# A change to a kernel

A Trainium2 kernel in raw Bass for eight cores. Each change is traced through the code before it is run; then its result is given, and at the end why.

## The inputs

From the reference program:

~~~python
D_MODEL = 1024
BATCH = 16
SEQ = 256
DEPTH = 4
DEC_BATCH = 4
DEC_SEQ = 1024
PAST_LEN = 256
GRID_W = 64
Q_BLOCK = 128
HA = 4
DA = 64
HB = 8
KVB = 2
DB = 64
HC = 8
DC = 64
NA_ROWS = 8
NA_COLS = 16
D_FF = 4 * D_MODEL
N_BRANCH = 3
ROPE_BASE = 10000.0
EPS = 1e-6
NEG = -1e30
QA = 2 * HA * DA
KA = 2 * HA * DA
VA = HA * 2 * DA
QB = HB * DB
KB = KVB * DB
VB = KVB * DB
QC = HC * DC
KC = HC * DC
VC = HC * DC
D_IN = QA + KA + VA + QB + KB + VB + QC + KC + VC + N_BRANCH * D_MODEL
SPLIT_IDX = (QA, QA + KA, QA + KA + VA, QA + KA + VA + QB, QA + KA + VA + QB + KB,
             QA + KA + VA + QB + KB + VB, QA + KA + VA + QB + KB + VB + QC,
             QA + KA + VA + QB + KB + VB + QC + KC, QA + KA + VA + QB + KB + VB + QC + KC + VC)
OUT_A = HA * 2 * DA
OUT_B = HB * DB
OUT_C = HC * DC
def setup_inputs(seed: int = 0) -> dict:
    key = jax.random.key(seed)
    ks = jax.random.split(key, 32)
    f32 = jnp.float32
    def nrm(k, shape, scale):
        return jax.random.normal(k, shape, f32) * scale
    L = PAST_LEN
    return {
        "x_prompt": nrm(ks[0], (BATCH, SEQ, D_MODEL), 1.0),
        "x_sample": nrm(ks[1], (DEC_BATCH, DEC_SEQ, D_MODEL), 1.0),
        "c": nrm(ks[2], (DEC_BATCH, D_MODEL), 1.0),
        "cache_a_k": nrm(ks[3], (DEC_BATCH, DEPTH, L, 2 * HA, DA), 1.0),
        "cache_a_v": nrm(ks[4], (DEC_BATCH, DEPTH, L, HA, 2 * DA), 1.0),
        "cache_b_k": nrm(ks[5], (DEC_BATCH, DEPTH, L, KVB, DB), 1.0),
        "cache_b_v": nrm(ks[6], (DEC_BATCH, DEPTH, L, KVB, DB), 1.0),
        "cache_c_k": nrm(ks[7], (DEC_BATCH, DEPTH, L, HC, DC), 1.0),
        "cache_c_v": nrm(ks[8], (DEC_BATCH, DEPTH, L, HC, DC), 1.0),
        "c_ctx": nrm(ks[9], (D_MODEL,), 1.0),
        "w_mod": nrm(ks[10], (DEPTH, D_MODEL, 6 * D_MODEL), D_MODEL ** -0.5),
        "b_mod": nrm(ks[11], (DEPTH, 6 * D_MODEL), 0.02),
        "g_norm1": 1.0 + nrm(ks[12], (DEPTH, D_MODEL), 0.1),
        "g_norm2": 1.0 + nrm(ks[13], (DEPTH, D_MODEL), 0.1),
        "w_in": nrm(ks[14], (DEPTH, D_MODEL, D_IN), D_MODEL ** -0.5),
        "b_gate": nrm(ks[15], (DEPTH, N_BRANCH * D_MODEL), 0.02),
        "lambda_qk": nrm(ks[16], (DEPTH, 4, DA), 0.1),
        "g_subln": 1.0 + nrm(ks[17], (DEPTH, 2 * DA), 0.1),
        "g_qnorm": 1.0 + nrm(ks[18], (DEPTH, DB), 0.1),
        "g_knorm": 1.0 + nrm(ks[19], (DEPTH, DB), 0.1),
        "rel_bias": nrm(ks[20], (DEPTH, HC, 2 * NA_ROWS - 1, 2 * NA_COLS - 1), 0.1),
        "w_branch_a": nrm(ks[21], (DEPTH, OUT_A, D_MODEL), OUT_A ** -0.5),
        "w_branch_b": nrm(ks[22], (DEPTH, OUT_B, D_MODEL), OUT_B ** -0.5),
        "w_branch_c": nrm(ks[23], (DEPTH, OUT_C, D_MODEL), OUT_C ** -0.5),
        "w_out": nrm(ks[24], (DEPTH, D_MODEL, D_MODEL), D_MODEL ** -0.5),
        "w_ff1": nrm(ks[25], (DEPTH, D_MODEL, D_FF), D_MODEL ** -0.5),
        "w_ff2": nrm(ks[26], (DEPTH, D_FF, D_MODEL), D_FF ** -0.5),
        "g_final": 1.0 + nrm(ks[27], (D_MODEL,), 0.1),
    }
~~~

## The kernel

This version passes the check below. Parts that the changes do not touch are left out, as marked.

~~~python
import itertools
import math
from collections import namedtuple
from contextlib import ExitStack
import numpy as np
import concourse.bass as bass
import concourse.mybir as mybir
from concourse.bass_utils import run_bass_kernel_spmd
F32 = mybir.dt.float32
BF16 = mybir.dt.bfloat16
AF = mybir.ActivationFunctionType
ALU = mybir.AluOpType
# ... lines 13 to 22 left out
NSTG = 3
WSLOT = 4096
C_QA, C_KA, C_VA, C_QB, C_KB, C_VB, C_QC, C_KC, C_VC, C_G = 0, 512, 1024, 1536, 2048, 2176, 2304, 2816, 3328, 3840
_SM = {}
_off = 0
for _n, _w in (("cvec", 8), ("bmod", 4 * 48), ("gn1", 32), ("gn2", 32), ("gfin", 8), ("bgate", 4 * 24),
               ("gsub", 4), ("gq", 4), ("gk", 4), ("mb", 20)):
    _SM[_n] = (_off, _w)
    _off += _w
# ... lines 32 to 36 left out
EC_AT = {(0, 0): (0, 0), (0, 1): (640, 0), (1, 0): (0, 0), (1, 1): (896, 4)}
NP = 5
LAG = 3
CTXW = {"A": (0, 4, 512), "B": (512, 1, 128), "C": (640, 4, 512)}
# ... lines 41 to 44 left out
        self.sem = es.enter_context(nc.semaphore(name))
# ... lines 46 to 48 left out
    def done(self, *key):
        self.count += 1
        self.table[key] = self.count
        return 1
    def at(self, *key):
        return self.known[key] if self.known else 1
def proj_items():
    a = [("A", "v", t, 0) for t in range(4)]
    for i, (d, j) in enumerate((("k", 0), ("k", 2), ("q", 0), ("q", 2))):
        a += [("A", d, j, 0), ("A", d, j + 1, 0), ("A", "v", 4 + i, 0), ("B", "q", i, 0)]
    a += [("A", "k", 0, 1), ("A", "k", 1, 1), ("B", "q", 0, 1), ("A", "k", 2, 1), ("A", "k", 3, 1), ("B", "q", 1, 1),
          ("B", "k", 0, 0), ("A", "q", 0, 1), ("A", "q", 1, 1), ("B", "k", 0, 1), ("A", "q", 2, 1), ("A", "q", 3, 1),
          ("B", "q", 2, 1), ("B", "q", 3, 1), ("B", "v", 0, 0), ("B", "v", 1, 0)]
# ... lines 62 to 67 stand in the diff
OORD = [(c, h) for h in range(2) for c in range(8)]
FORD = [(j, h) for h in range(2) for j in range(8)] + [(j, h) for j in range(8, 32) for h in range(2)]
EORD = [(c, h) for c in range(4) for h in range(2)] + [(c, h) for h in range(2) for c in range(4, 8)]
XORD = [(k, h) for k in range(8) for h in range(2)]
def norm_order(l, w):
    return OORD if w else EORD if l else XORD
def merge_order():
    return [(c, h, br) for cg in range(4) for br in range(3) for c in (2 * cg, 2 * cg + 1) for h in range(2)]
def dense_order():
    out = []
    for l in range(DEPTH):
        out += [("P", l) + t for t in PROJ["AB"]]
# ... lines 80 to 86 left out
DENSE_NO = {n: i for i, n in enumerate(DENSE)}
def weight_blocks():
    out = []
    def mod(l, b):
        out.append((("mod", l, b), ("M", l, b)))
    for b in range(4):
        mod(0, b)
    for l in range(DEPTH):
        out.append((("v", l, "A"), ("P", l, "A", "v", 7, 0)))
        out.append((("k", l, "A"), ("P", l, "A", "k", 3, 1)))
        out.append((("q", l, "B"), ("P", l, "B", "q", 3, 1)))
        out.append((("q", l, "A"), ("P", l, "A", "q", 3, 1)))
        out.append((("kv", l, "B"), ("P", l, "B", "v", 1, 0)))
# ... lines 100 to 102 left out
        out.append((("k", l, "C"), ("P", l, "C", "k", 3, 1)))
        out.append((("q", l, "C"), ("P", l, "C", "q", 3, 1)))
        out.append((("v", l, "C"), ("P", l, "C", "v", 7, 0)))
        for cg in range(4):
            for br in range(3):
                out.append((("g", l, cg, br), ("B", l, 2 * cg + 1, 1, br)))
        for cb in range(2):
            out.append((("o", l, cb), ("O", l, cb * 4 + 3, 1)))
        for b in range(8):
            out.append((("f", l, b), ("F", l, 4 * b + 3, 1)))
# ... lines 113 to 116 left out
        for c in range(8):
            out.append((("e", l, c), ("E", l, c, 1)))
# ... lines 119 to 123 left out
WNO = {b: i for i, (b, _) in enumerate(WBLK)}
Step = namedtuple("Step", "mix j qp parts col first last g")
Step.__doc__ = """Scores of one tile of Q (two heads, a half of the partitions each) with keys: 512 columns a head.
parts: (key tile, first query of the half, queries, first column of the step) each; col: the exponential's
bias; g: number of the unit (a tile of Q and a half)."""
def attention_steps(mix):
# ... lines 130 to 134 left out
    for g, (j, qp) in enumerate(units):
# ... lines 136 to 139 left out
        for hq in range(2):
            qs = 2 * qp + hq
            for ks in sorted({kt // 2 for kt in C_KT[qs]}) if mix == "C" else own:
                todo.append((((2 * ks + 1, hq * 256, 256, 0), (2 * ks, hq * 256, 256, 256)), ks * 4 + qs))
        for i, (parts, col) in enumerate(todo):
            steps.append(Step(mix, j, qp, parts, col, i == 0, i == len(todo) - 1, g))
    return steps
STEPS = attention_steps("A") + attention_steps("B") + attention_steps("C")
# ... lines 148 to 159 stand in the diff
TILE_ENDS = {i: [t for t, k in f if k == 7] for i, f in FILL.items()}
MOD_AT = {10 * g + 6: 4 + g for g in range(8)}
def build(known):
    nc = bass.Bass("TRN2", target_bir_lowering=False)
    es = ExitStack()
    with es:
        def din(name, shape):
            return nc.dram_tensor(name, list(shape), F32, kind="ExternalInput").ap()
        def dout(name, shape):
            return nc.dram_tensor(name, list(shape), F32, kind="ExternalOutput").ap()
# ... lines 170 to 189 left out
        def sb(name, shape, dt):
            return es.enter_context(nc.sbuf_tensor(name, list(shape), dt))
# ... lines 192 to 213 left out
        stage = sb("stage", [128, NSTG, 512], F32)
        rcb = sb("rcb", [128, 512], F32)
        Onb = sb("onb", [128, 2, 512], F32)
        dfb = sb("dfb", [128, 2, 512], F32)
        ps = es.enter_context(nc.psum_tensor("psall", [128, 8, 512], F32))
        def tally(name):
            t = Tally(es, nc, name, known)
            tallies.append(t)
            names.append(name)
# ... lines 223 to 234 left out
        EVA = tally("act_evicted")
# ... lines 236 to 241 left out
        EVD = tally("dve_evicted")
        T2D = tally("rot_read")
        FIN = tally("dve_tile_done")
        XND = tally("xnorm_done")
        AND = tally("attn_dve")
# ... lines 247 to 251 left out
        ONE = tally("ones_done")
        def dsem(name):
            return es.enter_context(nc.semaphore(name))
        w_a = [dsem(f"weights_a{i}") for i in range(NSLOT)]
        s_sm, s_cos, s_sin, s_lq, s_perm, s_ident = [dsem(n) for n in ("ld_sm", "ld_cos", "ld_sin", "ld_lq", "ld_perm",
                                                                     "ld_ident")]
        s_x = [dsem(f"ld_x{k}") for k in range(8)]
# ... lines 259 to 265 stand in the diff
        def KT(mix, j, c0, c1):
            o = (KBOFF if mix == "B" else KOFF) + j * 1280
            return arena[:, o + c0:o + c1]
        def Vt(mix, kt, c0, c1):
            if mix == "C" and kt >= 8:
                return dfb[:, :, :].rearrange("p a b -> p (a b)").bitcast(BF16)[:, kt % 8 * 768 + c0:kt % 8 * 768 + c1]
            o = VOFF + kt * 512 if mix == "A" else VBOFF + kt * 192 if mix == "B" else VCOFF[kt]
            return arena[:, o + c0:o + c1]
        def Vpairs(mix, kt, n):
            v = Vt(mix, kt, 0, 1)
            return bass.AP(v.tensor, v.offset, [list(v.ap[0]), [192, n], [128, 2], [1, 64]])
        def Vones(mix, kt, n):
            v = Vt(mix, kt, 64, 65)
            return bass.AP(v.tensor, v.offset, [list(v.ap[0]), [192, n], [1, 64]])
        def ECt(g, c0, c1):
            t = tf[:, g % 2 * 3:g % 2 * 3 + 3, :].rearrange("p a b -> p (a b)").bitcast(BF16)
            return t[:, c0:c1]
        def OT(c, c0, c1):
            return arena[:, OOFF + c * 1024 + c0: OOFF + c * 1024 + c1]
        def YT(c, c0, c1):
            return arena[:, c * 1024 + c0: c * 1024 + c1]
        def smc(name, a, b=None):
            o, _ = _SM[name]
            return sm[:, o + a: o + (a + 1 if b is None else b)]
        def bank(name):
# ... lines 291 to 307 stand in the diff
            n = DENSE_NO[name] - 4
            if n < 0:
# ... lines 310 to 316 stand in the diff
        def wait_weights(pe, b):
            i = WNO[b]
            pe.wait_ge(w_a[i % NSLOT], 16 * (i // NSLOT + 1))
        def pe_mod(pe, l, b, bk=7):
            wait_weights(pe, ("mod", l, b))
            wv = wpart(("mod", l, b), 0, 8, 512)
            for jj in range(4):
                j = b * 4 + jj
                for k in range(8):
                    i = pe.matmul(ps[:, bk, j:j + 1], wv[:, k, jj * 128:(jj + 1) * 128], cs[:, k:k + 1], start=k == 0,
# ... lines 327 to 333 left out
        def pe_rotate(pe, l, t):
            r = ROPES.index(t)
            name = ("P", l) + t
            if t[0] == "B":
                bs = [x for x in ROPES if x[0] == "B"]
# ... lines 339 to 341 left out
                    pe.wait_ge(LND.sem, LND.at("P", l, *bs[b - 2]))
                pe.matmul(ps[:, 6 + b % 2, :], bones[:, :], sqb[:, b % 2, :], start=True, stop=True).then_inc(
                    AUX.sem, AUX.done("bn", *name))
            pe.wait_ge(TMP.sem, TMP.at(*name))
            if r >= 2:
                pe.wait_ge(T2D.sem, T2D.at("P", l, *ROPES[r - 2]))
            pe.matmul(ps[:, 4 + r % 2, :], permb[:, :], tmpb[:, r % 2, :], start=True, stop=True).then_inc(
                AUX.sem, AUX.done("pm", *name))
        def pe_proj(pe, l):
            seen = set()
            for i, t in enumerate(PROJ["AB"]):
# ... lines 353 to 360 left out
                if dst == "v" and mix == "A":
                    for k in range(8):
                        pe.wait_ge(HTD.sem, HTD.at(l, 0, k, j // 4))
                        mm = pe.matmul(bank(name), hT[:, k, j * 128:(j + 1) * 128], wv[:, k, :], start=k == 0,
                                       stop=k == 7)
                elif dst == "v":
                    for x in range(4):
                        for k in range(8):
                            mm = pe.matmul(bank(name)[:, x * 128:(x + 1) * 128],
                                           hT[:, k, (4 * j + x) * 128:(4 * j + x + 1) * 128], wv[:, k, 128:256],
                                           start=k == 0, stop=k == 7)
                else:
                    for k in range(8):
                        mm = pe.matmul(bank(name), wv[:, k, j * 128:(j + 1) * 128], hT[:, k, h * 512:(h + 1) * 512],
# ... lines 375 to 378 left out
                if i and PROJ["AB"][i - 1][1] != "v":
                    pe_rotate(pe, l, PROJ["AB"][i - 1])
        def c_bank(t):
            return ps[:, 6 + PROJ["C"].index(t) % 2, :]
        def pe_fill(pe, l, ip):
            for t, k in FILL.get(ip, []):
                _, dst, j, h = t
                b = (dst, l, "C")
                if k == 0:
                    wait_weights(pe, b)
                    i = PROJ["C"].index(t)
                    if i >= 2:
                        pe.wait_ge(EVD.sem, EVD.at("P", l, *PROJ["C"][i - 2]))
                    elif i:
                        pe.wait_ge(AND.sem, AND.at("s", l, "A", 7))
                    else:
                        pe.wait_ge(AND.sem, AND.at("o", l, "A", 6))
# ... lines 396 to 402 left out
                    mm.then_inc(MMD.sem, MMD.done("P", l, *t))
        def pe_scores(pe, l, ip):
            st = STEPS[ip]
            if ip >= 2:
                pe.wait_ge(EXP.sem, EXP.at(l, ip - 2))
            else:
                n = DENSE_NO[("P", l) + PROJ["AB"][-1]]
# ... lines 410 to 415 left out
            if cbias:
                k1, q0, _, _ = st.parts[0]
                c0, ub = EC_AT[(st.qp, q0 // 256)]
                u0 = c0 + (6 - 2 * k1 + 8 * st.qp - ub) * 64 + q0
                if (ip - C_FIRST) % 7 == 2:
                    pe.wait_ge(s_ec[st.g % 2], 16 * (4 * l + st.g // 2 + 1))
                for x in range(2):
                    t = ECt(st.g, x * 1536 + u0, x * 1536 + u0 + 128)
                    b = bass.AP(t.tensor, t.offset, [list(t.ap[0]), [128, 2], [1, 256]])
                    pe.matmul(ps[:, 2 * (ip % 2) + x, :], identb[:, :], b, start=True, stop=False)
            for kt, q0, n, o in st.parts:
                stop = not cbias or o + n == 512
                for x in range(2):
                    p = slice(64 * x, 64 * x + 64)
                    i = pe.matmul(ps[:, 2 * (ip % 2) + x, o:o + n],
# ... lines 431 to 434 left out
        def wait_values(pe, l, st):
            if st.mix == "A":
                if st.g >= 1:
                    pe.wait_ge(AND.sem, AND.at("c", l, st.g - 1))
                if st.g >= 2:
                    pe.wait_ge(AND.sem, AND.at("s" if st.g % 2 else "o", l, "A", st.g - 2))
            elif st.mix == "B":
                pe.wait_ge(AND.sem, AND.at("x", l, st.g - 1) if st.g else AND.at("c", l, 7))
            elif st.g >= 2:
                pe.wait_ge(AND.sem, AND.at("o", l, "C", st.g - 2))
            elif st.g == 1:
                for t in PROJ["C"][-2:]:
                    pe.wait_ge(EVD.sem, EVD.at("P", l, *t))
            else:
                pe.wait_ge(AND.sem, AND.at("x", l, 7))
        def vbank(st, x):
            return 4 + x + (2 * (st.g % 2) if st.mix == "C" else 0)
        def v_and_ones(st, kt, x):
            c = 64 * x + (192 * st.j if st.mix == "C" else 0)
            return Vt(st.mix, kt, c, c + 128)
        def pe_values(pe, l, ip):
            st = STEPS[ip]
            pe.wait_ge(EXP.sem, EXP.at(l, ip))
            if st.first:
                wait_values(pe, l, st)
            for kt, q0, n, o in st.parts:
                stop = st.last and o + n == 512
                for x in range(2):
                    h = 2 * (st.j % 2) + x
                    i = pe.matmul(ps[:, vbank(st, x), q0:q0 + n],
                                  Vt("A", kt, h * 128, h * 128 + 128) if st.mix == "A" else v_and_ones(st, kt, x),
                                  pring[:, ip % NP, x, o:o + n], start=st.first, stop=stop)
# ... lines 467 to 471 left out
            for kt, q0, n, o in st.parts:
                stop = st.last and o + n == 512
                for x in range(2):
                    i = pe.matmul(ps[64 * x:64 * x + 64, 6 + st.g % 2, q0:q0 + n], ones[:, 0:64],
                                  pring[:, ip % NP, x, o:o + n], start=st.first, stop=stop)
            i.then_inc(PVD.sem, PVD.done(l, ip))
        def pe_subln(pe, l, g):
            pe.wait_ge(SQD.sem, SQD.at("sub", l, g))
            for x in range(2):
                i = pe.matmul(ps[64 * x:64 * x + 64, 7, :], ones[:, 0:64], sqb[:, g // 2 % 2 * 2 + x, :], start=True,
                              stop=True)
            i.then_inc(AUX.sem, AUX.done("sub", l, g))
        def subln_due(ip, after):
            if 0 <= ip - after < B_FIRST and STEPS[ip - after].last and STEPS[ip - after].g % 2:
                return STEPS[ip - after].g
            return None
        def pe_attention(pe, l):
            for ip in range(N_STEPS + LAG):
                if ip == 0:
                    pe.wait_ge(FIN.sem, FIN.at("P", l, "A", "q", 3, 1))
                    pe.wait_ge(KRD.sem, KRD.at("P", l, "A", "k", 3, 1))
                    pe.wait_ge(s_ck["A"], 16 * (l + 1))
                elif ip == B_FIRST:
                    pe.wait_ge(FIN.sem, FIN.at("P", l, "B", "q", 3, 1))
                    pe.wait_ge(KRD.sem, KRD.at("P", l, "B", "k", 0, 1))
                    pe.wait_ge(s_ck["B"], 16 * (l + 1))
                elif ip == C_FIRST:
                    pe.wait_ge(CKD.sem, CKD.at("P", l, "C", "q", 3, 1))
                    pe.wait_ge(s_ck["C"], 16 * (l + 1))
                if ip < N_STEPS:
                    pe_scores(pe, l, ip)
# ... lines 503 to 511 stand in the diff
                for m, first in (("A", 0), ("B", B_FIRST), ("C", C_FIRST)):
                    if ip == first + LAG:
                        for i in range(2):
                            pe.wait_ge(s_cv[m][i], 16 * (l + 1))
                pe_fill(pe, l, ip)
                for s in VALUES_AT.get(ip, []):
                    pe_values(pe, l, s)
                if subln_due(ip, 9) is not None:
                    pe_subln(pe, l, subln_due(ip, 9))
        def pe_merge(pe, l):
            for c, h, br in merge_order():
# ... lines 523 to 529 left out
                for k in range(8):
                    i = pe.matmul(bank(("G", l, c, h, br)), gv[:, k, cc * 128:(cc + 1) * 128],
# ... lines 532 to 534 left out
                if (c, h, br) == (0, 0, 2):
                    pe.wait_ge(AND.sem, AND.at("o", l, "C", 7))
                for k in range(4):
                    i = pe.matmul(bank(("B", l, c, h, br)), bv[:, k, cc * 128:(cc + 1) * 128],
                                  OT(br * 4 + k, h * 512, (h + 1) * 512), start=k == 0, stop=k == 3)
                i.then_inc(MMD.sem, MMD.done("B", l, c, h, br))
        def pe_wo(pe, l):
            for n, (c, h) in enumerate(OORD):
# ... lines 543 to 547 left out
                for k in range(8):
                    if c == 0:
                        pe.wait_ge(YRD.sem, YRD.at(l, k, h, 2))
                    i = pe.matmul(bank(("O", l, c, h)), wv[:, k, (c % 4) * 128:(c % 4 + 1) * 128],
# ... lines 552 to 555 left out
        def pe_ffn(pe, l):
            for n, (j, h) in enumerate(FORD):
# ... lines 558 to 563 left out
                for k in range(8):
                    if j == 0:
                        pe.wait_ge(HTD.sem, HTD.at(l, 1, k, h))
                    i = pe.matmul(bank(("F", l, j, h)), wv[:, k, jj * 128:(jj + 1) * 128],
# ... lines 568 to 575 left out
            for n, (c, h) in enumerate(EORD):
# ... lines 577 to 580 left out
                for j in range(32):
                    if c == 0:
                        pe.wait_ge(HRD.sem, HRD.at("F", l, j, h))
                    i = pe.matmul(bank(("E", l, c, h)), wv[:, j, :],
# ... lines 585 to 606 left out
        def act_square_x(act, l, w, n):
            k, h = norm_order(l, w)[n]
            if w == 1:
                act.wait_ge(EVD.sem, EVD.at("O", l, k, h))
            elif l:
                act.wait_ge(EVD.sem, EVD.at("E", l - 1, k, h))
            elif h == 0:
# ... lines 614 to 624 left out
            act.activation(out=r, in_=r, func=AF.Exp, scale=-0.5).then_inc(RSD.sem, RSD.done("N", l, w, h))
        def act_h(act, l, w, k, h):
            par = l % 2
            if k == 0 and h == 0:
                act.wait_ge(MTD.sem, MTD.at(l, "a2" if w else "a1"))
            act.wait_ge(XND.sem, XND.at(l, w, k, h))
            act.activation(out=hT[:, k, h * 512:(h + 1) * 512], in_=tf[:, k % 4, :], func=AF.Identity,
# ... lines 632 to 641 stand in the diff
                    eng.wait_ge(KRD.sem, KRD.at("P", *prev))
        def act_tile(act, l, t):
            mix, dst, j, h = t
            name = ("P", l) + t
            act.wait_ge(MMD.sem, MMD.at(*name))
            if dst == "v":
# ... lines 648 to 656 stand in the diff
                bs = [x for x in ROPES if x[0] == "B"]
                b = bs.index(t)
                if b >= 2:
                    act.wait_ge(AUX.sem, AUX.at("bn", "P", l, *bs[b - 2]))
                act.activation(out=sqb[:, b % 2, :], in_=bank(name), func=AF.Square).then_inc(SQD.sem, SQD.done(*name))
            if r >= 2:
                act.wait_ge(AUX.sem, AUX.at("pm", "P", l, *ROPES[r - 2]))
            act.activation(out=tmpb[:, r % 2, :], in_=bank(name), func=AF.Identity,
                           scale=1.0 if mix == "A" else smc("gq" if dst == "q" else "gk", l)).then_inc(
                TMP.sem, TMP.done(*name))
        def act_tile_rstd(act, l, t):
            name = ("P", l) + t
            s = rope_row(t)
            b = [x for x in ROPES if x[0] == "B"].index(t)
            act.wait_ge(AUX.sem, AUX.at("bn", *name))
            act.activation(out=tf[:, s + 1, :], in_=ps[:, 6 + b % 2, :], func=AF.Ln, bias=epsc[:, 0:1],
# ... lines 673 to 676 left out
        def act_tile_keys(act, l, t):
            mix, _, j, h = t
            name = ("P", l) + t
            act.wait_ge(FIN.sem, FIN.at(*name))
            act.activation(out=KT(mix, j, h * 512, (h + 1) * 512), in_=stage_of((l,) + t), func=AF.Identity).then_inc(
                KRD.sem, KRD.done(*name))
        def act_proj(act, l):
            items = PROJ["AB"]
            for i, t in enumerate(items):
# ... lines 686 to 691 left out
                if i and items[i - 1][:2] in (("B", "q"), ("B", "k")):
                    act_tile_rstd(act, l, items[i - 1])
                if i >= 2 and items[i - 2][1] == "k":
                    act_tile_keys(act, l, items[i - 2])
        def act_exp(act, l, ip):
# ... lines 697 to 699 left out
            act.activation(out=pring[:, ip % NP, :, :], in_=ps[:, 2 * (ip % 2):2 * (ip % 2) + 2, :], func=AF.Exp,
                           bias=smc("mb", STEPS[ip].col), scale=0.125).then_inc(EXP.sem, EXP.done(l, ip))
        def act_epilogue(act, l, ip):
            st = STEPS[ip]
            g = st.g
            out = ps[:, 6 + g % 2, :] if st.mix == "A" else rcb[:, :]
            if st.mix == "A":
                act.wait_ge(PVD.sem, PVD.at(l, ip))
            else:
                act.wait_ge(AND.sem, AND.at("r", l, st.mix, g))
# ... lines 710 to 712 left out
        def act_square(act, l, g):
            act.wait_ge(AND.sem, AND.at("d", l, g))
            s = g // 2 % 2 * 2
            act.activation(out=sqb[:, s:s + 2, :], in_=dfb[:, :, :], func=AF.Square).then_inc(
                SQD.sem, SQD.done("sub", l, g))
        def act_subln(act, l, g):
            act.wait_ge(AUX.sem, AUX.at("sub", l, g))
            act.activation(out=ps[:, 7, :], in_=ps[:, 7, :], func=AF.Ln, bias=epsc[:, 0:1],
                           scale=1.0 / 128).then_inc(LND.sem, LND.done("sub", l, g))
            act.wait_ge(LND.sem, LND.at("sub", l, g))
            act.activation(out=ps[:, 7, :], in_=ps[:, 7, :], func=AF.Exp, scale=-0.5).then_inc(
                RSD.sem, RSD.done("sub", l, g))
        def act_attention(act, l):
            for ip in range(N_STEPS + 4):
                if ip < N_STEPS:
                    act_exp(act, l, ip)
                for late, mixes in ((3, "A"), (4, "BC")):
                    if 0 <= ip - late < N_STEPS and STEPS[ip - late].last and STEPS[ip - late].mix in mixes:
# ... lines 731 to 735 left out
        def act_merge(act, l):
            order = merge_order()
            for n, t in enumerate(order):
                c, _, br = t
                act.wait_ge(MMD.sem, MMD.at("G", l, *t))
                if n >= 4:
                    if order[n - 4][2] == 0:
                        act.wait_ge(EVD.sem, EVD.at("B", l, *order[n - 4]))
                    else:
                        act.wait_ge(YRD.sem, YRD.at(l, *order[n - 4]))
                act.activation(out=tf[:, n % 4, :], in_=bank(("G", l) + t), func=AF.Sigmoid,
                               bias=smc("bgate", l * 24 + br * 8 + c)).then_inc(EVA.sem, EVA.done("G", l, *t))
# ... lines 748 to 755 left out
        def act_relu(act, l, n):
# ... lines 757 to 759 left out
            act.activation(out=tf[:, 4 + n % 4, :], in_=bank(("F", l) + FORD[n]), func=AF.Relu).then_inc(
                EVA.sem, EVA.done("F", l, *FORD[n]))
# ... lines 762 to 801 left out
        def dve_start(dve):
# ... lines 803 to 809 left out
            dve.tensor_scalar(out=identb[:, :], in0=identb[:, :], scalar1=8.0, scalar2=None, op0=ALU.mult).then_inc(
# ... lines 811 to 815 left out
            for l in range(DEPTH):
                lam_init = 0.8 - 0.6 * math.exp(-0.3 * l)
                b0 = l * 256
                dve.tensor_tensor(out=lsm[:, 0:64], in0=lqv[:, b0:b0 + 64], in1=lqv[:, b0 + 64:b0 + 128], op=ALU.mult)
                dve.tensor_tensor(out=lsm[:, 64:128], in0=lqv[:, b0 + 128:b0 + 192], in1=lqv[:, b0 + 192:b0 + 256],
                                  op=ALU.mult).then_inc(DVS.sem, DVS.done("prod", l))
# ... lines 822 to 830 left out
                dve.tensor_scalar(out=gsl[:, l:l + 1], in0=smc("gsub", l), scalar1=1.0 - lam_init, scalar2=None,
                                  op0=ALU.mult).then_inc(DVS.sem, DVS.done("gsl", l))
            dve.wait_ge(DVS.sem, DVS.at("gsl", DEPTH - 1))
        def dve_mod(dve, l, part):
            par = l % 2
            c0, c1 = (0, 16) if part == 0 else (16, 48)
            dve.wait_ge(MOD.sem, MOD.at(l, 11 if part else 3))
            dve.tensor_tensor(out=mT[:, par, c0:c1], in0=ps[:, 7, c0:c1], in1=smc("bmod", l * 48 + c0, l * 48 + c1),
# ... lines 839 to 841 left out
            dve.scalar_tensor_tensor(out=modA[:, par, part * 8:part * 8 + 8],
                                     in0=mT[:, par, part * 24 + 8:part * 24 + 16], scalar=1.0,
                                     in1=smc(g, l * 8, l * 8 + 8), op0=ALU.add, op1=ALU.mult).then_inc(
                MTD.sem, MTD.done(l, name))
        def dve_mod_block(dve, b):
            ip = [i for i, x in MOD_AT.items() if x == b][0]
            dve.wait_ge(MOD.sem, MOD.at(0, b))
            dve.tensor_tensor(out=mT[:, 0, 4 * b:4 * b + 4], in0=ps[:, 2 * (ip % 2), 4 * b:4 * b + 4],
                              in1=smc("bmod", 4 * b, 4 * b + 4), op=ALU.add).then_inc(MTD.sem, MTD.done(0, "block", b))
            if b == 11:
                dve.wait_ge(MTD.sem, MTD.at(0, "block", 11))
                dve.scalar_tensor_tensor(out=modA[:, 0, 8:16], in0=mT[:, 0, 32:40], scalar=1.0, in1=smc("gn2", 0, 8),
                                         op0=ALU.add, op1=ALU.mult).then_inc(MTD.sem, MTD.done(0, "a2"))
        def dve_xnorm(dve, l, w, k, h):
            if k == 0:
                dve.wait_ge(RSD.sem, RSD.at("N", l, w, h))
            if h or k >= 4:
                dve.wait_ge(HTD.sem, HTD.at(l, w, *((k - 4, h) if k >= 4 else (k + 4, 0))))
            dve.tensor_tensor(out=tf[:, k % 4, :], in0=xT[:, k, h * 512:(h + 1) * 512],
                              in1=rstd[:, h * 512:(h + 1) * 512], op=ALU.mult).then_inc(XND.sem, XND.done(l, w, k, h))
        def dve_tile(dve, l, t):
            mix, dst, j, h = t
# ... lines 864 to 877 stand in the diff
                if mix == "A":
                    i = dve.tensor_tensor(out=o, in0=bank(name), in1=cosT[:, c0:c1], op=ALU.mult)
                else:
                    i = dve.scalar_tensor_tensor(out=o, in0=bank(name), scalar=smc("gq" if dst == "q" else "gk", l),
                                                 in1=cosT[:, c0:c1], op0=ALU.mult, op1=ALU.mult)
                i.then_inc(EVD.sem, EVD.done(*name))
        def dve_tile_out(dve, l, t):
# ... lines 885 to 888 left out
            return stage_of((l,) + t)
        def dve_tile_rotated(dve, l, t):
            name = ("P", l) + t
            mix, _, _, h = t
            r = ROPES.index(t)
            a, b = tf[:, rope_row(t) + 2, :], tf[:, rope_row(t) + 3, :]
            dve.wait_ge(AUX.sem, AUX.at("pm", *name))
            dve.tensor_tensor(out=b, in0=ps[:, 4 + r % 2, :], in1=sinT[:, h * 512:(h + 1) * 512], op=ALU.mult).then_inc(
                T2D.sem, T2D.done(*name))
            dve.wait_ge(T2D.sem, T2D.at(*name))
# ... lines 899 to 901 left out
            else:
                dve.tensor_tensor(out=a, in0=a, in1=b, op=ALU.add).then_inc(T2D.sem, T2D.done("sum", *name))
        def dve_tile_scaled(dve, l, t):
            name = ("P", l) + t
            s = rope_row(t)
            dve.wait_ge(T2D.sem, T2D.at("sum", *name))
            dve.wait_ge(RSD.sem, RSD.at(*name))
            dve.tensor_tensor(out=dve_tile_out(dve, l, t), in0=tf[:, s + 2, :], in1=tf[:, s + 1, :],
                              op=ALU.mult).then_inc(FIN.sem, FIN.done(*name))
        def dve_proj(dve, l):
            items = PROJ["AB"]
# ... lines 913 to 915 left out
            for i, t in enumerate(items):
                prev = items[i - 1] if i and items[i - 1][1] != "v" else None
                if prev:
                    dve_tile_rotated(dve, l, prev)
                dve_tile(dve, l, t)
                if prev and prev[0] == "B":
                    dve_tile_scaled(dve, l, prev)
# ... lines 923 to 925 left out
        def dve_c_tile(dve, l, t):
            _, dst, j, h = t
            name = ("P", l) + t
            c0, c1 = h * 512, (h + 1) * 512
            dve.wait_ge(MMD.sem, MMD.at(*name))
            if dst == "q":
                dve.tensor_copy(out=QT("C", j, c0, c1), in_=c_bank(t)).then_inc(EVD.sem, EVD.done(*name))
                dve.wait_ge(EVD.sem, EVD.at(*name))
# ... lines 934 to 936 left out
            dve.tensor_copy(out=stage_of((l,) + t), in_=c_bank(t)).then_inc(EVD.sem, EVD.done(*name))
            dve.wait_ge(EVD.sem, EVD.at(*name))
            if dst == "k":
                i = dve.tensor_copy(out=KT("C", j, c0, c1), in_=stage_of((l,) + t))
            else:
                i = dve.tensor_copy(out=Vpairs("C", j, 4),
                                    in_=stage_of((l,) + t).rearrange("p (t x c) -> p t x c", t=4, x=2))
            i.then_inc(CKD.sem, CKD.done(*name))
        def dve_epilogue(dve, l, ip):
# ... lines 946 to 951 stand in the diff
            dve.wait_ge(RCP.sem, RCP.at(l, "A", g))
            for x in range(2):
                r = ps[64 * x:64 * x + 64, 6 + g % 2, :]
                for y in range(2):
                    p = slice(64 * y, 64 * y + 64)
                    if g % 2 == 0:
                        i = dve.tensor_tensor(out=Onb[p, x, :], in0=Onb[p, x, :], in1=r, op=ALU.mult)
                    else:
                        i = dve.scalar_tensor_tensor(out=dfb[p, x, :], in0=dfb[p, x, :], scalar=neglam[p, l:l + 1],
                                                     in1=r, op0=ALU.mult, op1=ALU.mult)
            i.then_inc(AND.sem, AND.done("o", l, "A", g))
            if g % 2 == 1:
                dve.wait_ge(AND.sem, AND.at("o", l, "A", g))
                dve.tensor_tensor(out=dfb[:, :, :], in0=dfb[:, :, :], in1=Onb[:, :, :], op=ALU.add).then_inc(
                    AND.sem, AND.done("d", l, g))
        def dve_sums(dve, l, ip):
            st = STEPS[ip]
            g = st.g
            dve.wait_ge(PVD.sem, PVD.at(l, ip))
            if g or st.mix == "C":
# ... lines 972 to 997 stand in the diff
            hp, qp = g // 4, g // 2 % 2
            for x in range(2):
                for y in range(2):
                    p = slice(64 * y, 64 * y + 64)
                    i = dve.scalar_tensor_tensor(out=OT(2 * hp + x, qp * 512, (qp + 1) * 512)[p, :], in0=dfb[p, x, :],
                                                 scalar=gsl[p, l:l + 1], in1=ps[64 * x:64 * x + 64, 7, :], op0=ALU.mult,
                                                 op1=ALU.mult)
            i.then_inc(AND.sem, AND.done("s", l, "A", g))
        def dve_attention(dve, l):
            for ip in range(N_STEPS + 5):
                if l == 0 and ip in MOD_AT:
                    dve_mod_block(dve, MOD_AT[ip])
                if 0 <= ip - 3 < N_STEPS and STEPS[ip - 3].last:
                    if STEPS[ip - 3].mix == "A":
# ... lines 1012 to 1016 left out
                if ip >= 5 and STEPS[ip - 5].last and STEPS[ip - 5].mix != "A":
# ... lines 1018 to 1020 left out
        def dve_merge(dve, l):
            for n, t in enumerate(merge_order()):
# ... lines 1023 to 1025 left out
                dve.wait_ge(EVA.sem, EVA.at("G", l, *t))
                dve.wait_ge(MMD.sem, MMD.at("B", l, *t))
                dve.tensor_tensor(out=acc if br == 0 else gate, in0=bank(("B", l) + t), in1=gate, op=ALU.mult).then_inc(
                    EVD.sem, EVD.done("B", l, *t))
                if br == 0:
                    continue
                dve.wait_ge(EVD.sem, EVD.at("B", l, *t))
# ... lines 1033 to 1038 left out
        def dve_residual(dve, l, kind, c, h):
# ... lines 1040 to 1042 left out
            dve.scalar_tensor_tensor(out=xs, in0=bank((kind, l, c, h)), scalar=mT[:, l % 2, col + c:col + c + 1], in1=xs,
                                     op0=ALU.mult, op1=ALU.add).then_inc(EVD.sem, EVD.done(kind, l, c, h))
# ... lines 1045 to 1051 left out
        def dve_hidden(dve, l, n):
            j, h = FORD[n]
            dve.wait_ge(EVA.sem, EVA.at("F", l, j, h))
            dve.tensor_tensor(out=arena[:, j * 1024 + h * 512:j * 1024 + (h + 1) * 512], in0=tf[:, 4 + n % 4, :],
                              in1=tf[:, 4 + n % 4, :], op=ALU.mult).then_inc(HRD.sem, HRD.done("F", l, j, h))
        def dve_y(dve, k, h):
# ... lines 1058 to 1060 left out
            dve.scalar_tensor_tensor(out=stage_of(("y", k, h)), in0=xT[:, k, h * 512:(h + 1) * 512],
                                     scalar=smc("gfin", k), in1=rstd[:, h * 512:(h + 1) * 512], op0=ALU.mult,
                                     op1=ALU.mult).then_inc(FIN.sem, FIN.done("y", k, h))
# ... lines 1064 to 1098 left out
        def pool_weights(pool, b):
# ... lines 1100 to 1110 left out
            elif kind in ("q", "k", "v"):
                src = wqkv_d[l, QKV_NO[(kind, b[2])]]
            elif kind == "kv":
                src = wkvb_d[l]
            elif kind == "g":
                src = wgb_d[l, b[2] * 3 + b[3]]
            elif kind == "o":
                src = wo_d[l, b[2]]
            elif kind == "f":
# ... lines 1120 to 1124 left out
        def pool_context(pool, l, mix):
            row, nj, _ = CTXW[mix]
            vrow, vn = CTXV[mix]
            if mix == "C":
                pool.wait_ge(PVD.sem, PVD.at(l, B_FIRST - 1))
                pool.wait_ge(AND.sem, AND.at("s", l, "A", 7))
            elif l:
# ... lines 1132 to 1136 left out
            for t in range(2):
                pool.dma_start(out=Vt(mix, 8 + t, 0, vn), in_=cv_d[l, t * 128:(t + 1) * 128, vrow:vrow + vn]).then_inc(
                    s_cv[mix][t], 16)
            if mix == "B":
                pool.memset(Vones("B", 0, 8), 1.0).then_inc(ONE.sem, ONE.done(l, "B"))
            elif mix == "C":
                pool.memset(Vones("C", 0, 24), 1.0)
                pool.memset(Vones("C", 6, 8), 1.0).then_inc(ONE.sem, ONE.done(l, "C"))
        def pool_bias(pool, l, g):
            if g == 0:
                pool.wait_ge(FIN.sem, FIN.at("P", l, *ROPES[-1]))
                pool.wait_ge(FIN.sem, FIN.at("P", l, *ROPES[-2]))
            elif g > 1:
                pool.wait_ge(SCD.sem, SCD.at(l, C_FIRST + 7 * (g - 1) - 1))
            pool.dma_start(out=ECt(g, 0, 3072), in_=rbx_d[l, g]).then_inc(
                s_ec[g % 2], 16)
        def gpsimd_program(pool):
            pool.dma_start(out=permb[:, :], in_=perm_d[:, :]).then_inc(s_perm, 16)
            pool.dma_start(out=identb[:, :], in_=ident_d[:, :]).then_inc(s_ident, 16)
            for b, _ in WBLK:
# ... lines 1157 to 1160 left out
                elif b[0] == "kv":
                    pool_bias(pool, b[1], 0)
                    pool_bias(pool, b[1], 1)
                elif b[0] == "v" and b[2] == "C":
                    pool_context(pool, b[1], "C")
                elif b[0] == "g" and b[2:] == (1, 0):
                    for g in range(2, 8):
                        pool_bias(pool, b[1], g)
        def sync_program(sp):
            sp.dma_start(out=sm[:, :], in_=sm_d[:, :]).then_inc(s_sm, 16)
            sp.dma_start(out=tf[:, 0:2, :].rearrange("p a b -> p (a b)"), in_=lqb_d[:, :]).then_inc(s_lq, 16)
            for k in range(8):
                sp.dma_start(out=xT[:, k, :], in_=xT_d[k * 128:(k + 1) * 128, :]).then_inc(s_x[k], 16)
            sp.dma_start(out=cosT[:, :], in_=cos_d[:, :]).then_inc(s_cos, 16)
            sp.dma_start(out=sinT[:, :], in_=sin_d[:, :]).then_inc(s_sin, 16)
            for l in range(DEPTH):
                for t in PROJ["AB"] + PROJ["C"]:
                    mix, dst, j, h = t
                    row, _, vn = CTXW[mix]
                    name = ("P", l) + t
                    if dst == "q":
                        continue
                    if mix == "C":
                        sp.wait_ge(EVD.sem, EVD.at(*name))
                    elif dst == "k":
# ... lines 1186 to 1192 stand in the diff
                    elif mix == "B":
                        sp.dma_start(out=nv_d[l, j * 512:(j + 1) * 512, row:row + vn].rearrange("(t p) c -> p t c", p=128),
                                     in_=stage_of((l,) + t).rearrange("p (t c) -> p t c", t=4)).then_inc(s_done, 16)
                    else:
                        sp.dma_start(out=nv_d[l, j * 128:(j + 1) * 128, row:row + vn],
                                     in_=stage_of((l,) + t)).then_inc(s_done, 16)
            for h in range(2):
# ... lines 1200 to 1209 stand in the diff
        scalar_program(nc.scalar)
        vector_program(nc.vector)
    return nc, {n: t.table for n, t in zip(names, tallies)}
def build_program():
    _, counted = build({})
    nc, again = build(counted)
    assert counted == again
# ... lines 1217 to 1241 left out
def _rbx_table(rel_bias):
# ... lines 1243 to 1251 left out
    c0 = np.clip(cq - 8, 0, 48)
    win = (ck[:, None] >= c0[None, :]) & (ck[:, None] < c0[None, :] + 16)
# ... lines 1254 to 1262 left out
def _prep(inputs):
    f = lambda a: np.ascontiguousarray(np.asarray(a, dtype=np.float32))
    I = {k: f(v) for k, v in inputs.items()}
# ... lines 1266 to 1299 left out
    w_gb = [np.concatenate([tiles(wi[:, :, C_G + br * 1024:C_G + (br + 1) * 1024], 256), tiles(I[n], 256)], axis=3)
            for br, n in enumerate(("w_branch_a", "w_branch_b", "w_branch_c"))]
# ... lines 1302 to 1313 left out
    for c in range(NCORE):
# ... lines 1315 to 1334 left out
        maps.append(m)
# ... lines 1336 to 1341 left out
def kernel(**inputs):
    maps = _prep(inputs)
    nc = _get_prog()
    res = run_bass_kernel_spmd(nc, maps, core_ids=list(range(NCORE)))
# ... lines 1346 to 1356 left out
    def vout(c0, c1, hh, dd):
        out = np.empty((16, DEPTH, 256, hh, dd), np.float32)
        for j in range(4):
            a = nv[j][:, :, c0:c1]
# ... lines 1361 to 1365 left out
~~~

## The check

Each version is built for the chip and then run in the instruction-level simulator with its race detector on. The run must end, and the outputs must be finite and agree with the reference within bounds. A version can fail by a data race, a semaphore race, a deadlock, NaN or inf, wrong values, a read of memory that it has not written, or a refusal by the build. The simulator fills memory that was never written with NaN and refuses most reads of bytes that still belong to an earlier tile.

## Change 1, to the kernel above

~~~diff
--- before.py
+++ after.py
@@ -62,6 +62,7 @@
     c = [("C", d, j, h) for d in "kq" for j in range(4) for h in range(2)] + [("C", "v", t, 0) for t in range(8)]
     return {"AB": a, "C": c}
 PROJ = proj_items()
+DVE_VALUES = [("A", "v", t, 0) for t in range(4)]
 ROPES = [t for t in PROJ["AB"] if t[1] != "v"]
 def rope_row(t):
     return 4 * ((ROPES.index(t) + 1) % 2)
@@ -148,12 +149,12 @@
 B_FIRST, C_FIRST, N_STEPS = 80, 160, len(STEPS)
 VALUES_AT = {}
 for _s, _st in enumerate(STEPS):
-    VALUES_AT.setdefault(_s + LAG + (1 if _st.mix == "A" and _st.first and _st.g else 0), []).append(_s)
-FILL_FROM = B_FIRST + 8
+    VALUES_AT.setdefault(_s + LAG + (1 if _st.first and (_st.mix == "A" and _st.g or _st.mix == "B" or _st.mix == "C" and _st.g == 0) else 0), []).append(_s)
+FILL_FROM = B_FIRST + 11
 FILL = {}
 _n = 0
-for _i, _w in enumerate(list(itertools.accumulate(2 if STEPS[_ip - LAG].first else 1 for _ip in range(FILL_FROM, C_FIRST)))):
-    while _n * (C_FIRST - FILL_FROM + 7) < _w * 8 * len(PROJ["C"]):
+for _i, _w in enumerate(list(itertools.accumulate(2 if STEPS[_ip - LAG].first or STEPS[_ip - LAG - 1].first else 1 for _ip in range(FILL_FROM, C_FIRST)))):
+    while _n * (C_FIRST - FILL_FROM + 14) < _w * 8 * len(PROJ["C"]):
         FILL.setdefault(FILL_FROM + _i, []).append((PROJ["C"][_n // 8], _n % 8))
         _n += 1
 assert _n == 8 * len(PROJ["C"])
@@ -259,7 +260,7 @@
         s_ck = {m: dsem(f"ld_ck{m}") for m in MIXES}
         s_cv = {m: [dsem(f"ld_cv{m}{t}") for t in range(2)] for m in MIXES}
         s_ec = [dsem("ld_bias0"), dsem("ld_bias1")]
-        s_st = [dsem(f"stored{i}") for i in range(NSTG)]
+        s_st = [dsem(f"stored{i}") for i in range(NSTG + 4)]
         def QT(mix, j, c0, c1):
             o = (QBOFF if mix == "B" else QOFF) + j * 1024
             return arena[:, o + c0:o + c1]
@@ -291,17 +292,23 @@
             return ps[:, DENSE_NO[name] % 4, :]
         def wpart(b, off, nk, ncols):
             return wring[:, WNO[b] % NSLOT, off:off + nk * ncols].rearrange("p (k n) -> p k n", k=nk)
-        stage_no = {}
+        slots = [stage[:, i, :] for i in range(NSTG)] + [t[:, i, :] for t in (Onb, dfb) for i in range(2)]
+        stage_at, users = {}, [[] for _ in slots]
+        def stage_place(name, i):
+            stage_at[name] = (i, len(users[i]))
+            users[i].append(name)
         for l in range(DEPTH):
-            for t in PROJ["AB"] + PROJ["C"]:
-                if t[1] != "q":
-                    stage_no[(l,) + t] = len(stage_no)
-        for h in range(2):
-            for k in range(8):
-                stage_no[("y", k, h)] = len(stage_no)
-        stage_names = list(stage_no)
+            for n, t in enumerate([t for t in PROJ["AB"] if t[1] != "q"]):
+                stage_place((l,) + t, n % len(slots))
+            for n, t in enumerate([t for t in PROJ["C"] if t[1] != "q"]):
+                stage_place((l,) + t, n % NSTG)
+        for n, (h, k) in enumerate(itertools.product(range(2), range(8))):
+            stage_place(("y", k, h), n % len(slots))
         def stage_of(name):
-            return stage[:, stage_no[name] % NSTG, :]
+            return slots[stage_at[name][0]]
+        def wait_slots_stored(eng, l):
+            for i in range(NSTG, len(slots)):
+                eng.wait_ge(s_st[i], 16 * (1 + max(n for x, (k, n) in stage_at.items() if k == i and x[0] == l)))
         def nbank(h):
             return ps[:, 6 if h else 4, :]
         def wait_bank(pe, name):
@@ -310,7 +317,7 @@
                 return
             wait_evicted(pe, DENSE[n])
         def wait_evicted(pe, prev):
-            if prev[0] in "GF" or (prev[0] == "P" and prev[2:4] == ("A", "v") and prev[4] >= 4):
+            if prev[0] in "GF" or (prev[0] == "P" and prev[3] == "v" and prev[2:] not in DVE_VALUES):
                 pe.wait_ge(EVA.sem, EVA.at(*prev))
             else:
                 pe.wait_ge(EVD.sem, EVD.at(*prev))
@@ -503,9 +510,11 @@
                 if ip == LAG:
                     pe.wait_ge(EVA.sem, EVA.at("P", l, "A", "v", 7, 0))
                     pe.wait_ge(EVD.sem, EVD.at("P", l, "A", "v", 3, 0))
+                    pe.wait_ge(T2D.sem, T2D.at("P", l, *ROPES[-2]))
+                    pe.wait_ge(T2D.sem, T2D.at("P", l, *ROPES[-1]))
                 elif ip == B_FIRST + LAG:
                     pe.wait_ge(ONE.sem, ONE.at(l, "B"))
-                    pe.wait_ge(EVD.sem, EVD.at("P", l, "B", "v", 1, 0))
+                    pe.wait_ge(EVA.sem, EVA.at("P", l, "B", "v", 1, 0))
                 elif ip == C_FIRST + LAG:
                     pe.wait_ge(ONE.sem, ONE.at(l, "C"))
                     pe.wait_ge(CKD.sem, CKD.at("P", l, "C", "v", 7, 0))
@@ -632,10 +641,10 @@
                            bias=mT[:, par, w * 24 + k:w * 24 + k + 1],
                            scale=modA[:, par, w * 8 + k:w * 8 + k + 1]).then_inc(HTD.sem, HTD.done(l, w, k, h))
         def wait_stage(eng, name):
-            i = stage_no[name]
-            if i >= NSTG:
-                eng.wait_ge(s_st[i % NSTG], 16 * (i // NSTG))
-                prev = stage_names[i - NSTG]
+            i, n = stage_at[name]
+            if n:
+                eng.wait_ge(s_st[i], 16 * n)
+                prev = users[i][n - 1]
                 if prev[1] == "C":
                     eng.wait_ge(CKD.sem, CKD.at("P", *prev))
                 elif prev[2] == "k":
@@ -648,9 +657,12 @@
                 wait_stage(act, (l,) + t)
                 act.activation(out=stage_of((l,) + t), in_=bank(name), func=AF.Identity).then_inc(
                     STA.sem, STA.done(*name))
-                if mix == "A" and j >= 4:
+                if mix == "A" and t not in DVE_VALUES:
                     act.activation(out=Vt("A", j, 0, 512), in_=bank(name), func=AF.Identity).then_inc(
                         EVA.sem, EVA.done(*name))
+                elif mix == "B":
+                    act.activation(out=Vpairs("B", 4 * j, 4), in_=bank(name).rearrange("p (t x c) -> p t x c", t=4, x=2),
+                                   func=AF.Identity).then_inc(EVA.sem, EVA.done(*name))
                 return
             r = ROPES.index(t)
             if mix == "B":
@@ -864,14 +876,10 @@
             name = ("P", l) + t
             c0, c1 = h * 512, (h + 1) * 512
             if dst == "v":
-                if mix == "A" and j >= 4:
+                if t not in DVE_VALUES:
                     return
                 dve.wait_ge(STA.sem, STA.at(*name))
-                if mix == "A":
-                    i = dve.tensor_copy(out=Vt("A", j, 0, 512), in_=bank(name))
-                else:
-                    i = dve.tensor_copy(out=Vpairs("B", 4 * j, 4), in_=bank(name).rearrange("p (t x c) -> p t x c", t=4, x=2))
-                i.then_inc(EVD.sem, EVD.done(*name))
+                dve.tensor_copy(out=Vt("A", j, 0, 512), in_=bank(name)).then_inc(EVD.sem, EVD.done(*name))
             else:
                 o = tf[:, rope_row(t) + 2, :]
                 dve.wait_ge(TMP.sem, TMP.at(*name))
@@ -946,6 +954,8 @@
             st = STEPS[ip]
             g = st.g
             dst = dfb if g % 2 else Onb
+            if g == 0:
+                wait_slots_stored(dve, l)
             dve.wait_ge(VLD.sem, VLD.at(l, g))
             dve.tensor_copy(out=dst[:, :, :], in_=ps[:, 4:6, :]).then_inc(AND.sem, AND.done("c", l, g))
             dve.wait_ge(AND.sem, AND.at("c", l, g))
@@ -972,26 +982,22 @@
                 dve.wait_ge(AND.sem, AND.at("o", l, st.mix, g - 1) if g else AND.at("o", l, "B", 7))
             else:
                 dve.wait_ge(AND.sem, AND.at("d", l, 7))
+            if st.mix == "B":
+                dve.tensor_copy(out=Onb[:, :, :], in_=ps[:, 4:6, :]).then_inc(AND.sem, AND.done("x", l, g))
+                dve.wait_ge(AND.sem, AND.at("x", l, g))
             for x in range(2):
-                i = dve.tensor_copy(out=rcb[64 * x:64 * x + 64, :], in_=ps[64 - 64 * x:128 - 64 * x, vbank(st, x), :])
+                s = slice(64 - 64 * x, 128 - 64 * x)
+                i = dve.tensor_copy(out=rcb[64 * x:64 * x + 64, :], in_=Onb[s, x, :] if st.mix == "B" else ps[s, vbank(st, x), :])
             i.then_inc(AND.sem, AND.done("r", l, st.mix, g))
-            if st.mix == "B":
-                for x in range(2):
-                    p = slice(64 * x, 64 * x + 64)
-                    i = dve.tensor_copy(out=Onb[p, g % 2, :], in_=ps[p, vbank(st, x), :])
-                i.then_inc(AND.sem, AND.done("x", l, g))
         def dve_scaled(dve, l, ip):
             st = STEPS[ip]
             g, c0, c1 = st.g, st.qp * 512, (st.qp + 1) * 512
             dve.wait_ge(RCP.sem, RCP.at(l, st.mix, g))
-            if st.mix == "B":
-                dve.wait_ge(AND.sem, AND.at("x", l, g))
-                i = dve.tensor_tensor(out=OT(4 + st.j, c0, c1), in0=Onb[:, g % 2, :], in1=rcb[:, :], op=ALU.mult)
-            else:
-                for x in range(2):
-                    p = slice(64 * x, 64 * x + 64)
-                    i = dve.tensor_tensor(out=OT(8 + st.j, c0, c1)[p, :], in0=ps[p, vbank(st, x), :], in1=rcb[p, :],
-                                          op=ALU.mult)
+            for x in range(2):
+                p = slice(64 * x, 64 * x + 64)
+                i = dve.tensor_tensor(out=OT((4 if st.mix == "B" else 8) + st.j, c0, c1)[p, :],
+                                      in0=Onb[p, x, :] if st.mix == "B" else ps[p, vbank(st, x), :], in1=rcb[p, :],
+                                      op=ALU.mult)
             i.then_inc(AND.sem, AND.done("o", l, st.mix, g))
         def dve_subln(dve, l, g):
             dve.wait_ge(RSD.sem, RSD.at("sub", l, g))
@@ -1186,7 +1192,7 @@
                         sp.wait_ge(FIN.sem, FIN.at(*name))
                     else:
                         sp.wait_ge(STA.sem, STA.at(*name))
-                    s_done = s_st[stage_no[(l,) + t] % NSTG]
+                    s_done = s_st[stage_at[(l,) + t][0]]
                     if dst == "k":
                         sp.dma_start(out=nkT_d[l, row + j * 128:row + (j + 1) * 128, h * 512:(h + 1) * 512],
                                      in_=stage_of((l,) + t)).then_inc(s_done, 16)
@@ -1200,10 +1206,9 @@
                 for k in range(8):
                     sp.wait_ge(FIN.sem, FIN.at("y", k, h))
                     sp.dma_start(out=yT_d[k * 128:(k + 1) * 128, h * 512:(h + 1) * 512],
-                                 in_=stage_of(("y", k, h))).then_inc(s_st[stage_no[("y", k, h)] % NSTG], 16)
-            n = len(stage_no)
-            for i in range(NSTG):
-                sp.wait_ge(s_st[i], 16 * ((n + NSTG - 1 - i) // NSTG))
+                                 in_=stage_of(("y", k, h))).then_inc(s_st[stage_at[("y", k, h)][0]], 16)
+            for i, names in enumerate(users):
+                sp.wait_ge(s_st[i], 16 * len(names))
         sync_program(nc.sync)
         gpsimd_program(nc.gpsimd)
         tensor_program(nc.tensor)
~~~

### Trace

1. Hunks in order.
- `DVE_VALUES`: names the four A value tiles 0 to 3.
- `VALUES_AT`, `FILL_FROM`, `FILL`: the values of each B unit's first step, and of C unit 0's, come one iteration later. The C projection starts at 91, with new weights.
- `s_st`: seven semaphores instead of three.
- `slots`, `stage_at`, `users`: `Onb` and `dfb` give four more staging slots. `wait_slots_stored` is new.
- `wait_evicted`: B values now go to `EVA`.
- `pe_attention`: two `T2D` waits at LAG; the B value wait becomes `EVA`.
- `wait_stage`: per-slot counts.
- `act_tile` and `dve_tile`: the B value copy moves to ScalarE.
- `dve_epilogue`: store waits at g == 0.
- `dve_sums`, `dve_scaled`: B copies banks 4 and 5 whole into `Onb` and reads SBUF afterwards.
- `sync_program`: slot semaphores and final counts.

2. Slot assignment. The non-q AB items number 20: v0..v3 = 0..3, k0, k1, v4 = 4..6, k2, k3, v5 = 7..9, v6 = 10, v7 = 11, k0..k3 of the second half = 12..15, B k = 16, 17, B v = 18, 19. Modulo 7, slot 3 (`Onb[:,0]`) takes v3, v6 and B k half 1. Slot 4 takes k0, v7 and B v0. Slot 5 (`dfb[:,0]`) takes k1, k0 half 1 and B v1. Slot 6 takes v4 and k1 half 1. The 16 C items use slots 0 to 2 only. C needs this, because `Onb` and `dfb` are busy by then.

3. Does the reuse wait match the store count? A user with index n waits `s_st[i]` for `16 * n`, which is every earlier store from that slot. The middle case v7 (slot 4, n = 1 in layer 0) waits 16, then `KRD` of k0, since `prev[2] == "k"`. That `KRD` was issued by ScalarE several items earlier, so ScalarE does not wait on its own future. B v1 waits two stores of slot 5 and `KRD` of k0 half 1, also earlier. For y, a predecessor in slots 0 to 2 may be a C tile (`CKD`), and in slots 3 to 6 an AB tile or y; y names have integers at positions 1 and 2, so neither branch takes them. At most one store per slot is in flight, which is what the Trainium skill's DMA page asks of a semaphore. The final wait is `16 * len(names)` per slot. The counts agree.

4. Can A's epilogue overwrite staged data? `wait_slots_stored(dve, l)` runs at g == 0, before the first write of `Onb`, and covers slots 3 to 6. `x[0] == l` excludes y, and each of the four slots has a user per layer, so `max` is never empty. Slot 3's last user, B k half 1, is also read by ScalarE in `act_tile_keys`, and its store waits only `FIN`. Is that read ordered before the DVE write? PE waits its `KRD` only at `B_FIRST`. However, ScalarE issues the key copy in `act_proj`, before every `act_exp`; the skill's PSUM page states a strict FIFO for ScalarE; PE waits `EXP.at(l, ip)` before the values; DVE waits `VLD`. That chain closes it. `dfb` is first written at g == 1, later still on DVE.

5. Can layer l+1 staging land on live data of layer l? C context values sit in `dfb` (`Vt` for kt >= 8) until the last C matmul. In layer l+1, v3 and v4 are evicted after `MMD` of their projections, which PE completes in program order after the C values. DVE's k tiles wait `AUX`, also later on PE. DVE reads of `Onb` in B end at `AND` "o" of B; `pe_merge` waits "o" of C 7, a later count on the same tally. The pool's DMA into `dfb` waits `AND` "s" of A 7, so A's reads are over, and PE waits `s_cv` before using it. Closed.

6. `wait_evicted` with `prev[3] == "v" and prev[2:] not in DVE_VALUES`: B v and A v4..v7 go to `EVA`, for which `act_tile` now has both increments. A C value name would ask a missing `EVA` key. C tiles use `c_bank` (banks 6, 7), and `pe_fill` waits `EVD` directly. The full `DENSE` list and the lines in `pe_scores` that wait for banks are left out; the printed users of `bank` are AB, merge, output and FFN tiles.

7. Moving B v off DVE removes an implied order: an `EVD` of B v1 came after DVE's reads of rotation banks 4 and 5. A's values write those banks from ip = LAG. The added lines wait `T2D.at` for `ROPES[-2]` and `ROPES[-1]`, the last user of each parity. Both rotations are issued inside `pe_proj` before attention, so no cycle forms. Banks 6 and 7 are read in projection by ScalarE ahead of the exponentials. Closed.

8. The ScalarE operand `Vpairs("B", 4 * j, 4)` has the pattern [192,4],[128,2],[1,64], the form that DVE wrote before; the input is one fp32 PSUM bank, legal for ScalarE, and the output is SBUF. Both copies are on one engine, so the bank is not shared with DVE. PE waits `EVA` of B v1 at B_FIRST + LAG, before the values at 84.

9. B epilogue. `dve_sums` for g waits `PVD`, then `AND` "o" g-1 (or "d" 7 at g = 0), so the readers of `Onb` are finished: A's last reader is the add that signals "d". The copy signals "x", and DVE waits for "x" before reading `Onb`, as the DVE page requires for a read after a write on one engine. For x = 0 the sums are in partitions 64..127, for x = 1 in 0..63, as `64 - 64 * x` selects. The output pass has `Onb[p, x, :]` and `rcb[p, :]` starting in the same quadrant, so the two-input hang rule is not met. `wait_values` for g >= 1 waits "x" g-1; the copy has then read both banks in full, and no later B read touches PSUM. C unit 0 waits "x" 7.

10. Schedule. B units are 10 steps. Step 80 moves to iteration 84 with 81: list order is [80, 81], so `start` comes first. Iteration 83 is empty. Exponential 85 needs pring slot 0, freed by step 80 at 84; scores at 84 need only exponential 82. Step 160 moves to 164, beside 161. The last step is not a first, so the loop's end still covers it. Suspicion of a cycle at 164: "x" 7 needs `PVD` of 159, issued at 162, and "o" 6, done at DVE iteration 154. No cycle.

11. `FILL`: 69 iterations from 91. Double weight falls at 93, 94, ..., 153, 154, so 14 extra: total 83 = C_FIRST - FILL_FROM + 14. At the last iteration n runs to 192, and the assertion holds. The first fill at 91 follows the subln matmul of g = 7 at 88, and the waits on `AND` "o" 6 and "s" 7 remain. `TILE_ENDS` derives from `FILL`.

12. Weighing. Every traced hazard closes on a printed wait. The riskiest access is DVE's first write of `Onb` over staged tiles, closed by `wait_slots_stored` plus the ScalarE order through `EXP` and `VLD`. What remains is the left-out bank waits in `pe_scores`, and any left-out use of `EVD` for B values. The forecast is a pass.

Verdict before the run: it passes the check (chance of passing: 82 in 100).

### Result

The version passed the check. It also gave the right result on a Trainium2 chip.

## Why change 1 passed

A near version failed with a data race:

~~~text
PsumBankConflict: PSUM bank conflict (core 0): PE WRITE(psall) and the earlier DVE READ(psall) both use PSUM bank 5, partitions 0-31, and nothing orders them: the earlier instruction is DVE instruction #139 and engine PE is only synchronized with DVE instructions through #137.
Prior Instruction I-28625 : DVE TensorTensor out=[dt.float32@tf_set+1536:[[4096, 128], [1, 512]]] in=[dt.float32@psall_set+2560:[[4096, 128], [1, 512]], dt.float32@sin_s_set+512:[[1024, 128], [1, 512]]] op=AluOpType.mult  update:S[rot_read]++1
[cut]
~~~

From that version to this one:

~~~diff
--- before.py
+++ after.py
@@ -511,4 +511,6 @@
                     pe.wait_ge(EVA.sem, EVA.at("P", l, "A", "v", 7, 0))
                     pe.wait_ge(EVD.sem, EVD.at("P", l, "A", "v", 3, 0))
+                    pe.wait_ge(T2D.sem, T2D.at("P", l, *ROPES[-2]))
+                    pe.wait_ge(T2D.sem, T2D.at("P", l, *ROPES[-1]))
                 elif ip == B_FIRST + LAG:
                     pe.wait_ge(ONE.sem, ONE.at(l, "B"))
~~~

The easiest place to break was PSUM bank 5, where the last rotation of the projection meets the first A values. `dve_tile_rotated` reads `ps[:, 4 + r % 2, :]`, and `vbank` sends A's values to banks 4 and 5.

Before the change, DVE copied the B value tiles after that rotation. An `EVD` wait for them, which `wait_evicted` then chose, therefore covered the read too. The exact waits in `pe_scores` are left out, so that path is likely. After the change those tiles signal `EVA` on ScalarE, which says nothing about DVE's last two rotations.

The message rule is that PE may not write a bank that DVE still reads unless something orders them. The near version lacks only the two `T2D` waits. Its DVE read starts at 2560 = 5 * 512, uses `sinT` from 512 (h = 1) and updates `rot_read`. `ROPES[-1]` has index 25, odd, so bank 5, and `rope_row` 0 puts its output at row 3, 1536, as printed. The pair is likely `("B", "q", 3, 1)` against A's values.

`T2D.at("P", l, *ROPES[-1])` orders bank 5, and the `ROPES[-2]` wait names bank 4's last reader. A run without only one of them: not run.

The trace in hindsight. The forecast was right. Step 7 decided it: it named the order lost when the B value copy left DVE and the two `T2D` waits that replace it, and the near run's bank 5 message confirms that hazard. Recounted: 20 non-q AB items, 16 non-q C items, a total fill weight of 83 over 69 iterations and 192 fill entries. Steps 6 and 12 left open the bank waits in `pe_scores` that are not printed; the simulator pass settles these for the checker, and the chip run gave the right result. How the old wait reached PE, which step 7 treats as an implied order, also rests on those lines.

When an eviction moves from one engine to another, list the earlier reads by the old engine that its semaphore also covered, and check that each PSUM bank written next is still ordered after the last such reader.
